# Final output drain: turning x back, copying it to the staging tile and storing it, shared among more engines and PSUM banks

A Trainium2 kernel in raw Bass, reviewed for correctness before it was run.

## The reference

~~~python
import jax, jax.numpy as jnp
from jax import lax
import numpy as np
D_MODEL = 1024
BATCH = 1
SEQ = 512
DEPTH = 2
A_WIDTH = 512
A_GROUPS = 8
A_CHUNK = 128
B_HEADS = 8
B_NOPE = 64
B_ROPE = 32
B_VDIM = 64
B_QK = B_NOPE + B_ROPE
B_Q_LORA = 384
B_KV_LORA = 256
Q_BLOCK = 128
ROPE_BASE = 10000.0
C_HEADS = 8
C_DK = 64
C_DV = 64
C_CONV = 4
C_CHUNK = 64
C_QKV = C_HEADS * (2 * C_DK + C_DV)
C_Z = C_HEADS * C_DV
N_BRANCH = 3
BRANCH_WIDTH = 512
D_FF = 4 * D_MODEL
EPS = 1e-6
SPLIT_SIZES = (A_WIDTH, A_WIDTH, B_Q_LORA, B_KV_LORA, B_ROPE, C_QKV, C_Z, C_HEADS, C_HEADS, N_BRANCH * D_MODEL)
D_IN = 2 * A_WIDTH + B_Q_LORA + B_KV_LORA + B_ROPE + C_QKV + C_Z + 2 * C_HEADS + N_BRANCH * D_MODEL
kernel_name = "hybrid_gated_gmlp_mla_deltanet"
def rms_norm(x, g):
    xf = x.astype(jnp.float32)
    y = xf * lax.rsqrt(jnp.mean(xf * xf, axis=-1, keepdims=True) + EPS)
    return (y * g.astype(jnp.float32)).astype(x.dtype)
def l2_normalize(x):
    xf = x.astype(jnp.float32)
    return xf * lax.rsqrt(jnp.sum(xf * xf, axis=-1, keepdims=True) + EPS)
def rope_tables(positions):
    half = B_ROPE // 2
    inv_freq = 1.0 / (ROPE_BASE ** (jnp.arange(half, dtype=jnp.float32) / half))
    ang = positions.astype(jnp.float32)[..., None] * inv_freq
    return jnp.cos(ang)[:, :, None, :], jnp.sin(ang)[:, :, None, :]
def rope_tail(x, cos, sin):
    half = B_ROPE // 2
    x_pass = x[..., :B_NOPE]
    x1 = x[..., B_NOPE:B_NOPE + half].astype(jnp.float32)
    x2 = x[..., B_NOPE + half:].astype(jnp.float32)
    rot = jnp.concatenate([x1 * cos - x2 * sin, x1 * sin + x2 * cos], axis=-1)
    return jnp.concatenate([x_pass, rot.astype(x.dtype)], axis=-1)
def spatial_gating_branch(a_u, a_v, sgu_norm_g, w_s, b_s):
    b, s, _ = a_u.shape
    n = s // A_CHUNK
    u = jax.nn.gelu(a_u, approximate=False)
    v = rms_norm(jax.nn.gelu(a_v, approximate=False), sgu_norm_g)
    vg = v.reshape(b, n, A_CHUNK, A_GROUPS, A_WIDTH // A_GROUPS)
    tril = jnp.tril(jnp.ones((A_CHUNK, A_CHUNK), dtype=bool))
    w = jnp.where(tril[None], w_s, jnp.zeros_like(w_s))
    sv = jnp.einsum('gts,bnsgc->bntgc', w, vg) + b_s.T[:, :, None]
    return u * sv.reshape(b, s, A_WIDTH)
def causal_block_attention(q, k, v):
    b, s, h, dq = q.shape
    nb = s // Q_BLOCK
    qb = q.reshape(b, nb, Q_BLOCK, h, dq).transpose(1, 0, 2, 3, 4)
    key_pos = jnp.arange(s)
    scale = dq ** -0.5
    def one_block(args):
        q_blk, i = args
        q_pos = i * Q_BLOCK + jnp.arange(Q_BLOCK)
        sc = jnp.einsum('bqhd,bkhd->bhqk', q_blk, k, preferred_element_type=jnp.float32) * scale
        sc = jnp.where(key_pos[None, :] <= q_pos[:, None], sc, -jnp.inf)
        p = jax.nn.softmax(sc, axis=-1)
        return jnp.einsum('bhqk,bkhv->bqhv', p.astype(v.dtype), v)
    out = lax.map(one_block, (qb, jnp.arange(nb)))
    return out.transpose(1, 0, 2, 3, 4).reshape(b, s, h, v.shape[-1])
def mla_branch(q_lat, kv_lat, k_rope, cos, sin, q_lat_norm_g, w_q_up, kv_lat_norm_g, w_kv_up, q_norm_g, k_norm_g):
    b, s, _ = q_lat.shape
    q = (rms_norm(q_lat, q_lat_norm_g) @ w_q_up).reshape(b, s, B_HEADS, B_QK)
    kv = (rms_norm(kv_lat, kv_lat_norm_g) @ w_kv_up).reshape(b, s, B_HEADS, B_NOPE + B_VDIM)
    k_nope, v = kv[..., :B_NOPE], kv[..., B_NOPE:]
    k = jnp.concatenate([k_nope, jnp.broadcast_to(k_rope[:, :, None, :], (b, s, B_HEADS, B_ROPE))], axis=-1)
    q = rope_tail(rms_norm(q, q_norm_g), cos, sin)
    k = rope_tail(rms_norm(k, k_norm_g), cos, sin)
    o = causal_block_attention(q, k, v)
    return o.reshape(b, s, B_HEADS * B_VDIM)
def causal_depthwise_conv(x, w):
    c = x.shape[-1]
    return lax.conv_general_dilated(x, w[:, None, :].astype(x.dtype), window_strides=(1,),
                                    padding=[(C_CONV - 1, 0)], dimension_numbers=('NWC', 'WIO', 'NWC'),
                                    feature_group_count=c)
def chunked_gated_delta_rule(q, k, v, g, beta):
    b, s, h, dk = q.shape
    dv = v.shape[-1]
    n = s // C_CHUNK
    q = q * (dk ** -0.5)
    def chunk(x):
        return x.reshape(b, n, C_CHUNK, h, -1).transpose(0, 3, 1, 2, 4)
    qc, kc, vc = chunk(q), chunk(k), chunk(v)
    gc = jnp.cumsum(g.reshape(b, n, C_CHUNK, h).transpose(0, 3, 1, 2), axis=-1)
    bc = beta.reshape(b, n, C_CHUNK, h).transpose(0, 3, 1, 2)
    tril = jnp.tril(jnp.ones((C_CHUNK, C_CHUNK), dtype=bool))
    strict = jnp.tril(jnp.ones((C_CHUNK, C_CHUNK), dtype=bool), -1)
    diff = gc[..., :, None] - gc[..., None, :]
    decay = jnp.exp(jnp.where(tril, diff, -jnp.inf))
    k_beta = kc * bc[..., None]
    v_beta = vc * bc[..., None]
    lower = jnp.where(strict, jnp.einsum('bhncd,bhnsd->bhncs', k_beta, kc) * decay, 0.0)
    a_mat = lower + jnp.eye(C_CHUNK, dtype=lower.dtype)
    rhs = jnp.concatenate([v_beta, k_beta * jnp.exp(gc)[..., None]], axis=-1)
    sol = lax.linalg.triangular_solve(a_mat, rhs, left_side=True, lower=True, unit_diagonal=True)
    u, w = sol[..., :dv], sol[..., dv:]
    intra = jnp.where(tril, jnp.einsum('bhncd,bhnsd->bhncs', qc, kc) * decay, 0.0)
    xs = tuple(jnp.moveaxis(t, 2, 0) for t in (qc, kc, u, w, intra, gc))
    def step(state, inp):
        q_i, k_i, u_i, w_i, a_i, g_i = inp
        v_new = u_i - jnp.einsum('bhck,bhkv->bhcv', w_i, state)
        o = (jnp.einsum('bhck,bhkv->bhcv', q_i * jnp.exp(g_i)[..., None], state)
             + jnp.einsum('bhcs,bhsv->bhcv', a_i, v_new))
        g_last = g_i[..., -1]
        state = (state * jnp.exp(g_last)[..., None, None]
                 + jnp.einsum('bhck,bhcv->bhkv', k_i * jnp.exp(g_last[..., None] - g_i)[..., None], v_new))
        return state, o
    state0 = jnp.zeros((b, h, dk, dv), dtype=jnp.float32)
    _, o = lax.scan(step, state0, xs)
    return o.transpose(1, 0, 3, 2, 4).reshape(b, s, h, dv)
def gated_deltanet_branch(c_qkv, c_z, c_b, c_a, conv_w, a_log, dt_bias, o_norm_g):
    b, s, _ = c_qkv.shape
    qkv = jax.nn.silu(causal_depthwise_conv(c_qkv, conv_w))
    q, k, v = jnp.split(qkv, [C_HEADS * C_DK, 2 * C_HEADS * C_DK], axis=-1)
    q = l2_normalize(q.reshape(b, s, C_HEADS, C_DK))
    k = l2_normalize(k.reshape(b, s, C_HEADS, C_DK))
    v = v.reshape(b, s, C_HEADS, C_DV).astype(jnp.float32)
    beta = jax.nn.sigmoid(c_b.astype(jnp.float32))
    g = -jnp.exp(a_log.astype(jnp.float32)) * jax.nn.softplus(c_a.astype(jnp.float32) + dt_bias.astype(jnp.float32))
    o = chunked_gated_delta_rule(q, k, v, g, beta)
    o = rms_norm(o, o_norm_g) * jax.nn.silu(c_z.reshape(b, s, C_HEADS, C_DV).astype(jnp.float32))
    return o.reshape(b, s, C_HEADS * C_DV).astype(c_qkv.dtype)
def setup_inputs(seed: int = 0) -> dict:
    key = jax.random.key(seed)
    ks = jax.random.split(key, 24)
    f32 = jnp.float32
    def nrm(k, shape, scale):
        return jax.random.normal(k, shape, f32) * scale
    def gain(k, shape):
        return 1.0 + 0.02 * jax.random.normal(k, shape, f32)
    x = jax.random.normal(ks[0], (BATCH, SEQ, D_MODEL), f32)
    offset = jax.random.randint(ks[1], (BATCH, 1), 0, 4096, dtype=jnp.int32)
    positions = offset + jnp.arange(SEQ, dtype=jnp.int32)[None, :]
    dt = jnp.exp(jax.random.uniform(ks[15], (DEPTH, C_HEADS), f32) * (jnp.log(0.1) - jnp.log(0.001)) + jnp.log(0.001))
    return {
        "x": x,
        "positions": positions,
        "norm1_g": gain(ks[2], (DEPTH, D_MODEL)),
        "w_in": nrm(ks[3], (DEPTH, D_MODEL, D_IN), D_MODEL ** -0.5),
        "sgu_norm_g": gain(ks[4], (DEPTH, A_WIDTH)),
        "w_spatial": nrm(ks[5], (DEPTH, A_GROUPS, A_CHUNK, A_CHUNK), A_CHUNK ** -0.5),
        "b_spatial": gain(ks[6], (DEPTH, A_GROUPS, A_CHUNK)),
        "q_lat_norm_g": gain(ks[7], (DEPTH, B_Q_LORA)),
        "w_q_up": nrm(ks[8], (DEPTH, B_Q_LORA, B_HEADS * B_QK), B_Q_LORA ** -0.5),
        "kv_lat_norm_g": gain(ks[9], (DEPTH, B_KV_LORA)),
        "w_kv_up": nrm(ks[10], (DEPTH, B_KV_LORA, B_HEADS * (B_NOPE + B_VDIM)), B_KV_LORA ** -0.5),
        "q_norm_g": gain(ks[11], (DEPTH, B_QK)),
        "k_norm_g": gain(ks[12], (DEPTH, B_QK)),
        "conv_w": nrm(ks[13], (DEPTH, C_CONV, C_QKV), C_CONV ** -0.5),
        "a_log": jnp.log(jax.random.uniform(ks[14], (DEPTH, C_HEADS), f32, 1.0, 16.0)),
        "dt_bias": dt + jnp.log(-jnp.expm1(-dt)),
        "o_norm_g": gain(ks[16], (DEPTH, C_DV)),
        "w_branch": nrm(ks[17], (DEPTH, N_BRANCH, BRANCH_WIDTH, D_MODEL), BRANCH_WIDTH ** -0.5),
        "w_out": nrm(ks[18], (DEPTH, D_MODEL, D_MODEL), D_MODEL ** -0.5),
        "norm2_g": gain(ks[19], (DEPTH, D_MODEL)),
        "w_ff1": nrm(ks[20], (DEPTH, D_MODEL, D_FF), D_MODEL ** -0.5),
        "w_ff2": nrm(ks[21], (DEPTH, D_FF, D_MODEL), D_FF ** -0.5),
    }
def reference(x, positions, norm1_g, w_in, sgu_norm_g, w_spatial, b_spatial, q_lat_norm_g, w_q_up,
              kv_lat_norm_g, w_kv_up, q_norm_g, k_norm_g, conv_w, a_log, dt_bias, o_norm_g,
              w_branch, w_out, norm2_g, w_ff1, w_ff2):
    b, s, d = x.shape
    cos, sin = rope_tables(positions)
    split_points = [int(c) for c in np.cumsum(SPLIT_SIZES)[:-1]]
    for l in range(DEPTH):
        h = rms_norm(x, norm1_g[l])
        proj = h @ w_in[l]
        a_u, a_v, q_lat, kv_lat, k_rope, c_qkv, c_z, c_b, c_a, gates = jnp.split(proj, split_points, axis=-1)
        y_a = spatial_gating_branch(a_u, a_v, sgu_norm_g[l], w_spatial[l], b_spatial[l])
        y_b = mla_branch(q_lat, kv_lat, k_rope, cos, sin, q_lat_norm_g[l], w_q_up[l],
                         kv_lat_norm_g[l], w_kv_up[l], q_norm_g[l], k_norm_g[l])
        y_c = gated_deltanet_branch(c_qkv, c_z, c_b, c_a, conv_w[l], a_log[l], dt_bias[l], o_norm_g[l])
        branches = jnp.stack([y_a, y_b, y_c], axis=2)
        y = jnp.einsum('bsnc,ncd->bsnd', branches, w_branch[l])
        gate = jax.nn.sigmoid(gates.reshape(b, s, N_BRANCH, d))
        merged = jnp.einsum('bsnd,bsnd->bsd', gate, y)
        x = x + merged @ w_out[l]
        h2 = rms_norm(x, norm2_g[l])
        x = x + jnp.square(jax.nn.relu(h2 @ w_ff1[l])) @ w_ff2[l]
    return x
_drawn_inputs = setup_inputs
def setup_inputs(seed=0):
    import zlib
    import numpy as np
    out = dict(_drawn_inputs(seed))
    spreads = {}
    factors = {'norm1_g': 2.69,
     'sgu_norm_g': 8.0,
     'b_spatial': 6.48,
     'q_lat_norm_g': 8.0,
     'kv_lat_norm_g': 8.0,
     'q_norm_g': 8.0,
     'k_norm_g': 8.0,
     'o_norm_g': 6.561}
    for name, (base, spread) in spreads.items():
        noise = np.random.default_rng([zlib.crc32(name.encode()), seed]).standard_normal(out[name].shape)
        drawn = base * np.exp(spread * noise) if base else spread * noise
        out[name] = __import__('jax').numpy.asarray(drawn.astype(out[name].dtype))
    for name, factor in factors.items():
        out[name] = (out[name] * factor).astype(out[name].dtype)
    return out
~~~

## The kernel before

This version passed the check below.

Parts that the change does not touch are left out, as marked.

~~~python
from contextlib import ExitStack
import numpy as np
import concourse.bass as bass
from concourse import mybir
F32 = mybir.dt.float32
F32R = mybir.dt.float32r
I32 = mybir.dt.int32
ALU = mybir.AluOpType
ACT = mybir.ActivationFunctionType
AX = mybir.AxisListType
P = 128
DEPTH = 2
SEQ = 512
D = 1024
TT = SEQ // P
KD = D // P
A_WIDTH, A_GROUPS = 512, 8
HEADS = 8
PAIRS = HEADS // 2
NOPE, ROPE, VDIM = 64, 32, 64
QK = NOPE + ROPE
Q_LORA, KV_LORA = 384, 256
CHUNK, CDIM = 64, 64
CHUNKS = SEQ // CHUNK
CONV = 4
FF = 4 * D
EPS = 1e-6
ROPE_BASE = 10000.0
NEG = -1.0e30
A_U, A_V = 0, 512
Q_LAT = 1024
KV_LAT = Q_LAT + Q_LORA
K_ROPE = KV_LAT + KV_LORA
C_Q = K_ROPE + ROPE
C_K, C_V = C_Q + 512, C_Q + 1024
C_Z = C_Q + 1536
C_B = C_Z + 512
C_A = C_B + HEADS
GATES = C_A + HEADS
D_IN = GATES + 3 * D
MISC_A, MISC_B, MISC_ROPE = 0, 32, 64
def chains(step):
    return [(par, step - par) for par in range(2) if 0 <= step - par < CHUNKS]
TILES = (
# ... lines 45 to 51 left out
TILE_NO = {t: n for n, t in enumerate(TILES)}
# ... lines 53 to 66 left out
UNITS = unit_order()
UNIT_NO = {u: n for n, u in enumerate(UNITS)}
U = len(UNITS)
UCOLS = 1024
RAW, RING = 2, 4
FF0 = UNIT_NO[("ff1", 0)]
assert U % RING == 0 and FF0 % RING == 0
CST = {}
# ... lines 75 to 79 left out
NCST = _at
NCST_F32 = CST["pair"][0]
LOW, STACK = 32, 32 + HEADS
FRONT, BACK = 1664, 160
PRM = {}
# ... lines 85 to 89 left out
NPRM = _at
ROUND = 1.5 * 2.0 ** 23
TWO_PI = (6.28125, 8117 * 2.0 ** -22, 2 * np.pi - 6.28125 - 8117 * 2.0 ** -22)
ROPE_STEPS = 16
# ... lines 94 to 122 left out
def hybrid_trunk(nc, stream, params, x, positions, constants, out):
    with ExitStack() as ctx:
        def sb(name, shape, dt=F32):
            return ctx.enter_context(nc.sbuf_tensor(name, shape, dt))
        def sem(name):
            return ctx.enter_context(nc.semaphore(name))
# ... lines 129 to 148 left out
        def at(kib, name, shape, dt=F32):
            with ExitStack() as below:
                if kib:
                    below.enter_context(nc.sbuf_tensor(f"below_{name}", [P, kib * 256], F32))
                return below.enter_context(nc.sbuf_tensor(name, shape, dt))
        tile2 = [P, 2, SEQ]
        selin = at(32, "selin", [STACK, (PAIRS + HEADS) * P])
        xT, merged = at(0, "xT", [P, KD, SEQ]), at(16, "merged", [P, KD, SEQ])
        xin, ost = at(16, "xin", [P, TT, D]), at(64, "ost", [P, TT, D])
        acc, rl = at(96, "acc", [P, SEQ]), at(98, "rl", [P, SEQ])
        bHi, bLo = at(32, "bHi", [P, 4, SEQ], F32R), at(40, "bLo", [P, 4, SEQ], F32R)
# ... lines 160 to 194 left out
        ps = ctx.enter_context(nc.psum_tensor("ps", [P, 8, 512], F32))
        def c(name, i=0, n=None, parts=P):
            a, b = CST[name]
            return cst[0:parts, a + i * (n or 0):(a + (i + 1) * n if n else b)]
        def p(name, i=None, parts=P):
            a, b = PRM[name]
            return prm[0:parts, a:b] if i is None else prm[0:parts, a + i:a + i + 1]
        ident = c("ident")
        const_zero, tri_done = sem("const_zero"), sem("tri_done")
        ident_in, tables_in, consts_done = sem("ident_in"), sem("tables_in"), sem("consts_done")
# ... lines 205 to 231 left out
        on_done, o_token_turned = sem("on_done"), sem("o_token_turned")
        z_scaled, gate_scaled = sem("z_scaled"), sem("gate_scaled")
        z_ready, oval_ready, bval_ready = sem("z_ready"), sem("oval_ready"), sem("bval_ready")
        b_hi, b_lo = sem("b_hi"), sem("b_lo")
        y_read, m_ready, m_hi, m_lo = sem("y_read"), sem("m_ready"), sem("m_hi"), sem("m_lo")
        lsq_ready, lsq_step, lsq_copied, lsq_turned = sem("lsq_ready"), sem("lsq_step"), sem("lsq_copied"), sem("lsq_turned")
        lat_stat = sem("lat_stat")
        lat_hi, lat_lo, kr_turned, kr_copied = sem("lat_hi"), sem("lat_lo"), sem("kr_turned"), sem("kr_copied")
        kr_placed = sem("kr_placed")
        rope_tables, qk_scaled, row_max_done = sem("rope_tables"), sem("qk_scaled"), sem("row_max_done")
        rope_first, rope_high, rope_second = sem("rope_first"), sem("rope_high"), sem("rope_second")
        up_done, up_copied, qkss_ready = sem("up_done"), sem("up_copied"), sem("qkss_ready")
        qk_root = sem("qk_root")
        qkr_ready, qk_ready, qk_turned, qk_copied_a = sem("qkr_ready"), sem("qk_ready"), sem("qk_turned"), sem("qk_copied_a")
        qk_copied_v = sem("qk_copied_v")
        score_done, scale_negated, prob_done, pT_done = sem("score_done"), sem("scale_negated"), sem("prob_done"), sem("pT_done")
        pT_copied, pv_done, pinv_ready, prob_scaled = sem("pT_copied"), sem("pv_done"), sem("pinv_ready"), sem("prob_scaled")
        asq_added = sem("asq_added")
        asq_ready, asq_step, ainv_ready, av_scaled = sem("asq_ready"), sem("asq_step"), sem("ainv_ready"), sem("av_scaled")
        au_ready, av_ready = sem("au_ready"), sem("av_ready")
        av_turned, vtok_ready, wsp_masked, wsp_turned = sem("av_turned"), sem("vtok_ready"), sem("wsp_masked"), sem("wsp_turned")
        wsp_copied, sv_done = sem("wsp_copied"), sem("sv_done")
        sums_full, x_added, relu_done = sem("sums_full"), sem("x_added"), sem("relu_done")
        f_hi, f_lo, fsq_step = sem("f_hi"), sem("f_lo"), sem("fsq_step")
        out_turned, ost_copied, out_stored = sem("out_turned"), sem("ost_copied"), sem("out_stored")
        vector_step, scalar_step = sem("vector_step"), sem("scalar_step")
        bank_read = [sem(f"bank_read{bank}") for bank in range(2)]
        per = PerLayer
        def bank_of(n):
            return ps[:, n % 2]
        def tile_bank(layer, n):
            return ps[:, 9 - n] if layer == 0 and 2 <= n <= 4 else bank_of(n)
        def probs(h):
            return (prob if h % 4 < 2 else probV)[:, h % 2]
        def turned_probs(h):
            return probT[:, h % 6] if h % 6 < 4 else probU[:, h % 6 - 4]
        def sums_bank(d):
            return ps[:, 2 + d % 6]
        block = ctx.enter_context(nc.Block())
        @block.sync
        def _(sp):
            def load_unit(n, slot):
                sp.dma_start(wraw[:, slot], stream[bass.ds(n, 1)].rearrange("a p n -> p (a n)")
                             ).then_inc(raw_loaded[slot], 16)
            for part in range(4):
                cols = np.s_[part * 256:(part + 1) * 256]
                sp.dma_start(xin[:, :, cols], x[:, cols].rearrange("(t p) d -> p t d", p=P)).then_inc(x_in[part], 16)
                if part == 1:
                    for slot in range(RAW):
                        load_unit(slot, slot)
            sp.dma_start(cst[:, P:], constants[:, P:NCST_F32]).then_inc(tables_in, 16)
            sp.dma_start(posi[:], positions).then_inc(tables_in, 16)
            sp.dma_start(selin[:], constants[0:STACK, CST["pair"][0]:CST["sel"][1]]).then_inc(tables_in, 16)
            sp.dma_start(prm[:, PRM["bsp"][0]:], params[0][:, PRM["bsp"][0]:]).then_inc(tables_in, 16)
            with sp.Fori(1, DEPTH * U // RAW) as turn:
                n = turn * RAW
                for slot in range(RAW):
                    sp.wait_ge(unit_split, n + slot - RAW + 1)
                    load_unit(n + slot, slot)
        @block.gpsimd
        def _(pool):
            def high(slot, loads):
                pool.wait_ge(raw_loaded[slot % RAW], 16 * loads)
                pool.sem_inc(split_begun, 1)
                nc.gpsimd.tensor_scalar(wHi[:, slot], wraw[:, slot % RAW], 1.0, 0.0, ALU.mult, ALU.add).then_inc(unit_high, 1)
            def low(slot, done_before):
                pool.wait_ge(unit_high, done_before + 1)
                nc.gpsimd.tensor_tensor(wLo[:, slot], wraw[:, slot % RAW], wHi[:, slot].bitcast(F32),
                                        ALU.subtract).then_inc(unit_split, 1)
            def split(slot, loads, done_before):
                high(slot, loads)
                low(slot, done_before)
            for slot in range(RAW):
                high(slot, 1)
            for slot in range(RAW):
                low(slot, slot)
            for slot in range(RAW, RING):
                split(slot, slot // RAW + 1, slot)
            with pool.Fori(1, DEPTH * U // RING) as turn:
                n = turn * RING
                for slot in range(RING):
                    pool.wait_ge(unit_done, n + slot - RING + 1)
                    split(slot, turn * (RING // RAW) + (slot // RAW + 1), n + slot)
        @block.tensor
        def _(pe):
            pe.wait_ge(ident_in, 16)
            for layer in range(DEPTH):
                mm = nc.tensor.matmul
                def S(n):
                    return ps[:, 2 + n]
                def passes(o, l, lc, r, rc, start, stop):
                    (lh, ll), (rh, rl) = l, r
                    mm(o, lh[lc], rh[rc], start=start, stop=False)
                    mm(o, lh[lc], rl[rc], start=False, stop=False)
                    return mm(o, ll[lc], rh[rc], start=False, stop=stop)
                def turn_x(columns):
                    for d in columns:
# ... lines 329 to 334 left out
                        for t in range(TT):
                            last = nc.tensor.transpose(sums_bank(d)[:, t * P:(t + 1) * P], xin[:, t, d * P:(d + 1) * P], ident)
                        last.then_inc(x_turned, 1)
                def sum_stream(norm):
                    pe.wait_ge(acc_step, 7 * norm + 7)
                    pe.wait_ge(tables_in, 64)
                    mm(S(2), c("ones"), acc[:], start=True, stop=True).then_inc(stat_summed, 1)
                def wide_sums(d2s, b, unit, done, norm):
                    half, kk = d2s
                    slot = unit % RING
                    pe.wait_ge(unit_split, layer * per.unit_split + done)
                    for dd in range(4):
                        d = 4 * half + dd
                        if kk == 0 and d == 6:
                            pe.wait_ge(x_added, layer * per.x_added + norm[1] + 1)
                        if kk == 0 and d == 7:
                            pe.wait_ge(x_added, layer * per.x_added + norm[1] + 2)
                        if kk == 0 and d == 6 and norm[0] is not None:
                            pe.wait_ge(sq_ready, 8 * norm[0] + 1)
                        if kk == 0 and d == 7 and norm[0] is not None:
                            pe.wait_ge(acc_step, 7 * norm[0] + 1)
                        for i in range(2):
                            k, w = 2 * kk + i, i * 512 + dd * P
                            last = passes(sums_bank(d), (wHi, wLo), np.s_[:, slot, w:w + P], (fHi[b], fLo[b]), np.s_[:, k], k == 0, k == 7)
                        if kk == 3 and dd < 3:
                            last.then_inc(sums_full, 1)
                    last.then_inc(unit_done, 1)
                def turn_out(d):
                    pe.wait_ge(x_added, layer * per.x_added + 32 + d + 1)
                    if d >= 2:
                        pe.wait_ge(ost_copied, d - 1)
                    for t in range(TT):
                        last = nc.tensor.transpose(bank_of(d)[:, t * P:(t + 1) * P], xT[:, d, t * P:(t + 1) * P], ident)
                    last.then_inc(out_turned, 1)
                def project(tile, steps=range(KD)):
                    n, u = TILE_NO[tile], UNIT_NO[tile]
                    if steps[0] == 0:
                        if layer == 0 and n in (5, 6):
                            pe.wait_ge(bank_read[n % 2], 1)
                        elif n >= 7 or layer and n >= 2:
                            pe.wait_ge(bank_read[n % 2], layer * per.bank_read + n // 2)
                        pe.wait_ge(unit_split, layer * per.unit_split + u + 1)
                    slot = u % RING
                    for k in steps:
                        if n == 0:
                            pe.wait_ge(h_lo, layer * per.h_lo + k + 1)
                        last = passes(tile_bank(layer, n), (wHi, wLo), np.s_[:, slot, k * P:(k + 1) * P], (hHi, hLo), np.s_[:, k], k == 0, k == KD - 1)
                    if steps[-1] == KD - 1:
                        last.then_inc(unit_done, 1)
                def high_step(slot, k):
                    pe.wait_ge(unit_high, slot + 1)
                    pe.wait_ge(h_lo, k + 1)
                    mm(bank_of(slot), wHi[:, slot, k * P:(k + 1) * P], hHi[:, k], start=k == 0, stop=False)
                    mm(bank_of(slot), wHi[:, slot, k * P:(k + 1) * P], hLo[:, k], start=False, stop=False)
                def low_step(slot, k):
                    pe.wait_ge(unit_split, slot + 1)
                    last = mm(bank_of(slot), wLo[:, slot, k * P:(k + 1) * P], hHi[:, k], start=False, stop=k == KD - 1)
                    if k == KD - 1:
                        last.then_inc(unit_done, 1)
# ... lines 394 to 398 left out
                def turn_keys():
                    pe.wait_ge(ksum_copied, layer * per.ksum_copied + 1)
                    for t in range(TT):
                        last = nc.tensor.transpose(S(3)[:, t * P:(t + 1) * P], ksum[:, t * P:(t + 1) * P], ident)
                    last.then_inc(ksum_turned, 1)
                def sum_squares(i):
# ... lines 405 to 412 left out
                def turn_decay():
                    pe.wait_ge(decay_rows, layer * per.decay_rows + 1)
                    for t in range(TT):
                        last = nc.tensor.transpose(S(1)[:, t * STACK:(t + 1) * STACK], xrow[0:STACK, t * P:(t + 1) * P],
                                                   c("ident", parts=STACK)[:, 0:STACK])
                    last.then_inc(g_turned, 1)
                def cumulate():
# ... lines 420 to 426 left out
                def turn_rows():
                    pe.wait_ge(rows_split, layer * per.rows_split + 1)
                    for kind, turned in enumerate((a_turned, c_turned)):
                        for t in range(TT):
                            last = nc.tensor.transpose(S(3 + kind)[0:STACK, t * P:(t + 1) * P], absplit[:, kind, t].bitcast(F32), ident)
                        last.then_inc(turned, 1)
                def exponents(tt, par):
# ... lines 434 to 457 left out
                def prep(tt):
# ... lines 459 to 466 left out
                    for j in range(PAIRS):
                        last = nc.tensor.transpose(S(pair)[:, j * P:(j + 1) * P], kqT[:, 0, j, ts], ident)
                    last.then_inc(k_turned, 1)
                    for j in range(PAIRS):
                        last = nc.tensor.transpose(S(pair + 1)[:, j * P:(j + 1) * P], vT[:, j, ts], ident)
                    last.then_inc(v_turned, 1)
                def spread_rows(n):
# ... lines 474 to 853 left out
        def _(act):
# ... lines 855 to 857 left out
            def stream_high(norm, ready, count):
# ... lines 859 to 864 left out
                for d in range(KD):
                    act.wait_ge(ready, count + d + 1)
                    nc.scalar.activation(hHi[:, d], sums_bank(d), ACT.Copy, scale=p(gain, d))
                    nc.scalar.copy(xT[:, d], sums_bank(d)).then_inc(x_copied, 1)
                    if d:
                        square(d - 1)
                square(KD - 1)
            def stream_root(norm):
                act.wait_ge(stat_summed, norm + 1)
                nc.scalar.activation(rl[:], ps[:, 4], ACT.Ln, bias=epsb[:], scale=1.0 / D).then_inc(rl_done, 1)
                act.wait_ge(rl_done, norm + 1)
                nc.scalar.activation(rstdT[:], rl[:], ACT.Exp, scale=-0.5).then_inc(rstd_ready, 1)
            def store_stream(norm):
                act.wait_ge(x_copied, 8 * norm + 8)
                act.dma_start(out.rearrange("(p a) d -> p (a d)", p=P), xT[:].rearrange("p k s -> p (k s)")).then_inc(x_stored, 16)
            stream_high(0, x_turned, 0)
            store_stream(0)
# ... lines 882 to 884 left out
            for ch in range(2):
# ... lines 886 to 888 left out
                nc.scalar.copy(inclr[64 * ch:64 * ch + 64], c("incl")[64 * ch:64 * ch + 64, 64 * ch:64 * ch + 64])
            nc.scalar.copy(identr[:], ident).then_inc(consts_done, 1)
            steps = Steps()
            for layer in range(DEPTH):
# ... lines 893 to 899 left out
                def branch_gates(br, first, after=None):
                    gate = sg if first else sg2
                    for d in range(KD):
# ... lines 903 to 905 left out
                        if n >= 2:
                            act.wait_ge(y_read, layer * per.y_read + n - 1)
                        f(gate[:, d % 2], bank_of(TILE_NO[tile]), ACT.Sigmoid).then_inc(bank_read[TILE_NO[tile] % 2], 1)
                        if after:
                            after(d)
                        if first == 2 and d >= 1:
                            act.wait_ge(m_ready, layer * per.m_ready + d)
                            nc.scalar.copy(fHi[0][:, d - 1], merged[:, d - 1]).then_inc(m_hi, 1)
                    if first == 2:
                        act.wait_ge(m_ready, layer * per.m_ready + 8)
                        nc.scalar.copy(fHi[0][:, 7], merged[:, 7]).then_inc(m_hi, 1)
                act.wait_ge(x_stored, layer * per.x_stored + 16)
                def take_conv(i):
# ... lines 919 to 923 left out
                    if i < 8:
# ... lines 925 to 928 left out
                        if i == 4:
                            nc.scalar.copy(ksum[:], S(0)).then_inc(ksum_copied, 1)
                def chunk_exps(tt):
                    for m in (2 * tt, 2 * tt + 1):
# ... lines 933 to 984 left out
                def take_z(j):
                    n = TILE_NO[("z", j)]
                    act.wait_ge(z_scaled, layer * per.z_scaled + j + 1)
                    f(szz[:, j], bank_of(n), ACT.Silu).then_inc(bank_read[n % 2], 1)
                    if j == 3:
                        act.wait_ge(bank_read[n % 2], layer * per.bank_read + n // 2 + 1)
# ... lines 991 to 998 left out
                act.wait_ge(kr_turned, layer * per.kr_turned + 1)
                nc.scalar.copy(krope[:], S(4)[:, 0:TT * ROPE].rearrange("p (t r) -> p t r", t=TT)).then_inc(kr_copied, 1)
                take_z(0)
                act.wait_ge(lsq_step, layer * per.lsq_step + 1)
                nc.scalar.copy(lsums[:, 0:SEQ], S(2))
                nc.scalar.copy(lsums[:, SEQ:], S(3)[:, 0:P]).then_inc(lsq_copied, 1)
                take_z(1)
                for hf in range(2):
# ... lines 1007 to 1026 left out
                for hf in range(2):
                    for ch in range(2):
                        rows = np.s_[64 * ch:64 * ch + 32]
                        act.wait_ge(corner_done, layer * per.corner_done + 2 * hf + ch + 1)
                        nc.scalar.copy(gated[rows, 2 * hf:2 * hf + 2, 0, :, 32:64],
                                       S((4 + 2 * hf + ch) % 6)[rows].rearrange("p (t h s) -> p t h s", t=2, h=HEADS)).then_inc(corner_placed, 1)
                def square_o(tt):
# ... lines 1034 to 1040 left out
                def copy_output(step):
                    act.wait_ge(o_done, layer * per.o_done + step + 1)
                    for par, m in chains(step):
                        rows = np.s_[64 * (m % 2):64 * (m % 2) + 64]
                        ins = nc.scalar.copy(o_tm[rows, m // 2].rearrange("p (j q v) -> p j q v", j=PAIRS, q=2)[:, :, par],
                                             S(step % 2)[rows, 0:256].rearrange("p (j v) -> p j v", j=PAIRS))
                    ins.then_inc(o_copied, 1)
                    if step and step % 2 == 0:
                        square_o(step // 2 - 1)
                for step in range(CHUNKS + 1):
                    rows = np.s_[0:64] if step == 0 else np.s_[64:128] if step == CHUNKS else np.s_[0:128]
                    act.wait_ge(tr_done, layer * per.tr_done + step + 1)
                    nc.scalar.copy(vnew[rows, step % 2].rearrange("p j v -> p (j v)"), S(2)[rows, 256:512]).then_inc(vnew_done, 1)
                    if step in (4, 6, 8):
                        root_o((step - 4) // 2)
# ... lines 1056 to 1058 left out
                act.wait_ge(oval_ready, layer * per.oval_ready + 3)
                nc.scalar.copy(bHi[early], oval[early]).then_inc(b_hi, 1)
                act.wait_ge(oval_ready, layer * per.oval_ready + 4)
                nc.scalar.copy(bHi[final], oval[final]).then_inc(b_hi, 1)
                def latent_high(j):
                    if j < 5:
# ... lines 1065 to 1092 left out
                def copy_heads(m):
                    act.wait_ge(qk_turned, layer * per.qk_turned + m + 1)
                    dst, gain = (khT, p("kgt", 0, QK)) if m < 4 else (qhT, p("qgt", 0, QK))
                    f(dst[0:QK, 2 * m % 8:2 * m % 8 + 2], ps[0:QK, 2 + 2 * (m % 2):4 + 2 * (m % 2)], ACT.Copy, scale=gain).then_inc(qk_copied_a, 1)
                heads_scale(1, 0)
                act.wait_ge(qkr_ready, layer * per.qkr_ready + 1)
# ... lines 1099 to 1108 left out
                def outputs_high(i):
                    act.wait_ge(pv_done, layer * per.pv_done + 2 * i + 2)
                    nc.scalar.copy(bHi[:, :, i * P:(i + 1) * P], S(4 + i % 2).rearrange("p (j n) -> p j n", j=4)).then_inc(b_hi, 1)
                def scale_probs(n):
                    w = (n // 8 + 1) * P
# ... lines 1114 to 1145 left out
                for g in range(2):
                    act.wait_ge(wsp_turned, layer * per.wsp_turned + g + 1)
                    nc.scalar.copy(wspT[:, 4 * g:4 * g + 4].rearrange("p g n -> p (g n)"), S(1 + g)).then_inc(wsp_copied, 1)
                act.wait_ge(score_done, layer * per.score_done + 32)
                act.dma_start(xT[:].rearrange("p k s -> p (k s)"), out.rearrange("(p a) d -> p (a d)", p=P)).then_inc(x_loaded, 16)
                branch_gates(1, 1)
                act.wait_ge(unit_done, layer * per.unit_done + UNIT_NO[("y1", 3)] + 1)
                for j in range(4):
                    act.wait_ge(bval_ready, layer * per.bval_ready + j + 1)
                    nc.scalar.copy(bHi[:, j], aval[:, j]).then_inc(b_hi, 1)
                branch_gates(0, 2)
                stream_high(2 * layer + 1, x_added, layer * per.x_added)
                stream_root(2 * layer + 1)
                if layer < DEPTH - 1:
                    act.wait_ge(h_lo, (layer + 1) * per.h_lo)
                    act.dma_start(prm[:], params[layer + 1]).then_inc(prm_loaded, 16)
                for q in range(4):
                    for n in range(8):
                        act.wait_ge(relu_done, layer * per.relu_done + 8 * q + n + 1)
                        if n == 0:
                            act.wait_ge(unit_done, layer * per.unit_done + q * 16 + (FF0 - 16))
                        f(fHi[q % 2][:, n], relu[:, n % 2], ACT.Square).then_inc(f_hi, 1)
                if layer < DEPTH - 1:
                    stream_high(2 * layer + 2, x_added, layer * per.x_added + 32)
                    store_stream(2 * layer + 2)
                    stream_root(2 * layer + 2)
                else:
                    for d in range(KD):
                        act.wait_ge(out_turned, d + 1)
                        nc.scalar.copy(ost[:, :, d * P:(d + 1) * P], bank_of(d).rearrange("p (t n) -> p t n", t=TT)).then_inc(ost_copied, 1)
                        if d in (3, 5, 7):
                            act.wait_ge(ost_copied, d + 1)
                            cols = np.s_[(0 if d == 3 else (d - 1) * P):(d + 1) * P]
                            act.dma_start(out[:, cols].rearrange("(t p) d -> p t d", p=P), ost[:, :, cols]).then_inc(out_stored, 16)
            act.wait_ge(x_stored, 16 * DEPTH)
            act.wait_ge(prm_loaded, 16 * DEPTH)
            act.wait_ge(out_stored, 48)
        @block.vector
        def _(dve):
            turns, steps = Steps(), Steps()
            nc.vector.memset(headr[:].bitcast(F32), 0.0)
            nc.vector.memset(pairr[:].bitcast(F32), 0.0).then_inc(const_zero, 1)
            nc.vector.memset(slope[:], -1.0)
            nc.vector.memset(sgn[LOW:], -1.0)
            nc.vector.memset(sgn[0:LOW], 1.0)
            nc.vector.memset(epsb[:], EPS)
            nc.vector.memset(epsb64[:], CDIM * EPS)
            nc.vector.memset(epsqk[:], QK * EPS)
            def sums_ready(d, full, done):
                if d % 4 < 3:
                    dve.wait_ge(sums_full, full + d // 4 * 3 + d % 4 + 1)
                else:
                    dve.wait_ge(unit_done, done + d // 4 * 4 + 4)
            def stream_low(norm, full, done):
                gain = "g2" if norm % 2 else "g1"
                def low(d):
                    dve.wait_ge(x_copied, 8 * norm + d + 1)
                    nc.vector.scalar_tensor_tensor(hLo[:, d], sums_bank(d), p(gain, d), hHi[:, d].bitcast(F32), ALU.mult, ALU.subtract).then_inc(h_lo, 1)
# ... lines 1204 to 1210 left out
                for d in range(KD):
                    if norm:
                        sums_ready(d, full, done)
                        nc.vector.tensor_tensor(sums_bank(d), sums_bank(d), xT[:, d], ALU.add).then_inc(x_added, 1)
                    if d:
                        low(d - 1)
# ... lines 1217 to 1254 left out
            for layer in range(DEPTH):
                tt_, ts_, stt = nc.vector.tensor_tensor, nc.vector.tensor_scalar, nc.vector.scalar_tensor_tensor
                def S(n):
                    return ps[:, 2 + n]
                def scaled(o, tile):
                    dve.wait_ge(unit_done, layer * per.unit_done + UNIT_NO[tile] + 1)
                    return tt_(o, bank_of(TILE_NO[tile]), rstdT[:], ALU.mult)
                def take(o, tile):
                    scaled(o, tile).then_inc(bank_read[TILE_NO[tile] % 2], 1)
                def branch_merge(br, first, after=None, finished=None):
                    gate = sg if first else sg2
                    for d in range(KD):
                        if d % 2 == 0:
                            for gate_d in (d, d + 1):
                                tile = (f"gate{br}", gate_d)
                                scaled(bank_of(TILE_NO[tile]), tile).then_inc(gate_scaled, 1)
                        n = TILE_NO[(f"gate{br}", d)]
                        dve.wait_ge(bank_read[n % 2], layer * per.bank_read + n // 2 + 1)
# ... lines 1273 to 1291 left out
                dve.wait_ge(unit_done, layer * per.unit_done + UNIT_NO[("misc", 0)] + 1)
                b0 = bank_of(0)
                dve.wait_ge(rstd_ready, layer * per.rstd_ready + 1)
                stt(xrow[0:STACK], b0[0:STACK], sgn[:], rstdT[0:STACK], ALU.mult, ALU.mult).then_inc(vector_step, 1)
# ... lines 1296 to 1387 left out
                def scale_z(j):
                    scaled(bank_of(TILE_NO[("z", j)]), ("z", j)).then_inc(z_scaled, 1)
                xt = ps[:, 2:4].rearrange("p b (j i) -> p (b j) i", j=16)
                heads_of = lambda g, kind: gated[32 * g:32 * g + 32, :, kind, :, 32 * (g % 2):32 * (g % 2) + 32]
# ... lines 1392 to 1401 left out
                dve.wait_ge(lanes_zero, layer * per.lanes_zero + 1)
                nc.vector.memset(ps[:, 2:4].rearrange("p b n -> p (b n)")[:, ::33], 1.0).then_inc(lanes_set, 1)
                token_rows(0)
                take_lat(1)
# ... lines 1406 to 1516 left out
                def rotate(x, o, scratch, other, table, order):
# ... lines 1518 to 1525 left out
                    dve.wait_ge(rope_second, layer * per.rope_second + order + 1)
                    return tt_(o2, scratch[1], other, ALU.add)
                def rotate_queries(half):
                    hd = np.s_[4 * half:4 * half + 4]
# ... lines 1530 to 1572 left out
                for m in (5, 6):
                    dve.wait_ge(qk_turned, layer * per.qk_turned + m + 1)
                    ts_(qhT[0:QK, 2 * m - 8:2 * m - 6], ps[0:QK, 2 + 2 * (m % 2):4 + 2 * (m % 2)], p("qgt", 0, QK), None,
                        ALU.mult).then_inc(qk_copied_v, 1)
                dve.wait_ge(scale_negated, layer * per.scale_negated + 1)
# ... lines 1578 to 1642 left out
                for q in range(4):
                    for n in range(8):
                        seen = 8 * q + n
                        dve.wait_ge(unit_done, layer * per.unit_done + q * 16 + (FF0 + n + 1))
                        if seen == 0:
                            dve.wait_ge(rstd_ready, layer * per.rstd_ready + 2)
                            dve.wait_ge(x_copied, (layer + 1) * per.x_copied)
                        if seen >= 2:
                            dve.wait_ge(f_lo, layer * per.f_lo + seen - 1)
                        stt(relu[:, n % 2], bank_of(n), 0.0, rstdT[:], ALU.max, ALU.mult).then_inc(relu_done, 1)
                        dve.wait_ge(relu_done, layer * per.relu_done + seen + 1)
                        tt_(bank_of(n), relu[:, n % 2], relu[:, n % 2], ALU.mult).then_inc(fsq_step, 1)
                        dve.wait_ge(fsq_step, layer * per.fsq_step + seen + 1)
                        dve.wait_ge(f_hi, layer * per.f_hi + seen + 1)
                        tt_(fLo[q % 2][:, n], bank_of(n), fHi[q % 2][:, n].bitcast(F32), ALU.subtract).then_inc(f_lo, 1)
                    if q == 3 and layer < DEPTH - 1:
                        zero_rows()
                    full, done = layer * per.sums_full + 6 * q + 6, layer * per.unit_done + q * 16 + FF0 + 8
                    if q == 3 and layer < DEPTH - 1:
                        stream_low(2 * layer + 2, full, done)
                    else:
                        for d in range(KD):
                            sums_ready(d, full, done)
                            tt_(xT[:, d], xT[:, d], sums_bank(d), ALU.add).then_inc(x_added, 1)
def shape_constants():
    t = np.zeros((P, NCST), np.float32)
    def put(name, a):
        a = np.asarray(a, np.float32)
        t[:a.shape[0], CST[name][0]:CST[name][0] + a.reshape(a.shape[0], -1).shape[1]] = a.reshape(a.shape[0], -1)
    i, m = np.arange(P)[:, None], np.arange(P)[None, :]
    same = (i // CHUNK) == (m // CHUNK)
    put("ident", i == m)
    put("incl", np.where(same & (i <= m), 0.0, NEG))
    put("strict", np.where(same & (i < m), 0.0, NEG))
    put("level", np.stack([np.where((i // (2 * s) == m // (2 * s)) & (i // s % 2 == 0) & (m // s % 2 == 1), -1.0, 0.0)
                           for s in (1, 2, 4, 8, 16, 32)], 1))
    h8, h = np.arange(HEADS)[:, None, None], np.arange(HEADS)[None, :, None]
    twice = lambda a: np.concatenate([a, np.zeros((LOW - HEADS,) + a.shape[1:], bool), a])
    put("sel", twice(np.broadcast_to(h8 == h, (HEADS, HEADS, P))))
    j = np.arange(PAIRS)[None, :, None]
    put("pair", twice(h8 == 2 * j + np.arange(P)[None, None, :] // 64))
    put("ind", np.arange(8)[None, None, :] == 2 * j + np.arange(P)[:, None, None] // 64)
    put("block", same)
    put("ones", np.ones((P, P)))
    put("reset", np.broadcast_to(np.arange(SEQ)[None] % CHUNK != 0, (P, SEQ)))
    put("causal", np.where(m <= i, 0.0, NEG))
    put("tril", m <= i)
    half = ROPE // 2
    freq = (np.float32(1) / (np.float32(ROPE_BASE) ** (np.arange(half, dtype=np.float32) / np.float32(half)))).astype(np.float32)
    put("freq", np.broadcast_to(freq, (P, half)))
    return t
def lay_out_weights(w_in, w_q_up, w_kv_up, w_branch, w_out, w_ff1, w_ff2):
    stream = np.zeros((DEPTH * U, P, UCOLS), np.float32)
    at_col = {"q": C_Q, "k": C_K, "v": C_V, "z": C_Z, "lat": Q_LAT, "av": A_V, "au": A_U}
    def tiles(w, k0, nk, c0, n):
        return w[k0 * P:(k0 + nk) * P, c0:c0 + n].reshape(nk, P, n).transpose(1, 0, 2)
    for l in range(DEPTH):
        for u, (kind, i) in enumerate(UNITS):
# ... lines 1701 to 1724 left out
            dst[:, :t.shape[1] * t.shape[2]] = t.reshape(P, -1)
    return stream
def lay_out_params(norm1_g, sgu_norm_g, w_spatial, b_spatial, q_lat_norm_g, kv_lat_norm_g, q_norm_g, k_norm_g,
                   conv_w, a_log, dt_bias, o_norm_g, norm2_g):
# ... lines 1729 to 1731 left out
    for l in range(DEPTH + 1):
# ... lines 1733 to 1747 left out
        put(l, "wsp", w_spatial[src].transpose(1, 0, 2).reshape(P, -1))
    return t
def kernel(x, positions, norm1_g, w_in, sgu_norm_g, w_spatial, b_spatial, q_lat_norm_g, w_q_up,
           kv_lat_norm_g, w_kv_up, q_norm_g, k_norm_g, conv_w, a_log, dt_bias, o_norm_g,
# ... lines 1752 to 1764 left out
    args = [nc.dram_tensor(n, v.shape, mybir.dt.from_np(v.dtype), kind="ExternalInput").ap() for n, v in arrays.items()]
    out = nc.dram_tensor("out", (SEQ, D), F32, kind="ExternalOutput").ap()
    hybrid_trunk(nc, args[0], args[1], args[2], args[3], args[4], out)
    r = run_bass_kernel_spmd(nc, [arrays], core_ids=[0])
    return r.results[0]["out"].reshape(1, SEQ, D)
~~~

## The change

The change shortens the tail of the kernel after the last feed-forward block. Column blocks 6 and 7 are transposed into the PSUM banks 4 and 5, which the feed-forward sums no longer need, so those transposes need not wait for earlier copies. VectorE takes the copies of blocks 5 and 6 into `ost`, counted by the new `ost_moved`, while ScalarE keeps blocks 0 to 4 and 7. The last two stores are issued by the sync engine, so ScalarE need not stop to issue them.

~~~diff
--- before.py
+++ after.py
@@ -252,9 +252,9 @@
         av_turned, vtok_ready, wsp_masked, wsp_turned = sem("av_turned"), sem("vtok_ready"), sem("wsp_masked"), sem("wsp_turned")
         wsp_copied, sv_done = sem("wsp_copied"), sem("sv_done")
         sums_full, x_added, relu_done = sem("sums_full"), sem("x_added"), sem("relu_done")
         f_hi, f_lo, fsq_step = sem("f_hi"), sem("f_lo"), sem("fsq_step")
-        out_turned, ost_copied, out_stored = sem("out_turned"), sem("ost_copied"), sem("out_stored")
+        out_turned, ost_copied, ost_moved, out_stored = sem("out_turned"), sem("ost_copied"), sem("ost_moved"), sem("out_stored")
         vector_step, scalar_step = sem("vector_step"), sem("scalar_step")
         bank_read = [sem(f"bank_read{bank}") for bank in range(2)]
         per = PerLayer
         def bank_of(n):
@@ -264,8 +264,10 @@
         def probs(h):
             return (prob if h % 4 < 2 else probV)[:, h % 2]
         def turned_probs(h):
             return probT[:, h % 6] if h % 6 < 4 else probU[:, h % 6 - 4]
+        def turn_bank(d):
+            return ps[:, (0, 1, 0, 1, 0, 1, 4, 5)[d]]
         def sums_bank(d):
             return ps[:, 2 + d % 6]
         block = ctx.enter_context(nc.Block())
         @block.sync
@@ -287,8 +289,12 @@
                 n = turn * RAW
                 for slot in range(RAW):
                     sp.wait_ge(unit_split, n + slot - RAW + 1)
                     load_unit(n + slot, slot)
+            for d, copied in ((4, 5), (6, 6)):
+                sp.wait_ge(ost_copied, copied)
+                sp.wait_ge(ost_moved, copied - 4)
+                sp.dma_start(out[:, d * P:(d + 2) * P].rearrange("(t p) d -> p t d", p=P), ost[:, :, d * P:(d + 2) * P]).then_inc(out_stored, 16)
         @block.gpsimd
         def _(pool):
             def high(slot, loads):
                 pool.wait_ge(raw_loaded[slot % RAW], 16 * loads)
@@ -360,12 +366,12 @@
                             last.then_inc(sums_full, 1)
                     last.then_inc(unit_done, 1)
                 def turn_out(d):
                     pe.wait_ge(x_added, layer * per.x_added + 32 + d + 1)
-                    if d >= 2:
+                    if 2 <= d < 6:
                         pe.wait_ge(ost_copied, d - 1)
                     for t in range(TT):
-                        last = nc.tensor.transpose(bank_of(d)[:, t * P:(t + 1) * P], xT[:, d, t * P:(t + 1) * P], ident)
+                        last = nc.tensor.transpose(turn_bank(d)[:, t * P:(t + 1) * P], xT[:, d, t * P:(t + 1) * P], ident)
                     last.then_inc(out_turned, 1)
                 def project(tile, steps=range(KD)):
                     n, u = TILE_NO[tile], UNIT_NO[tile]
                     if steps[0] == 0:
@@ -1169,15 +1175,14 @@
                     stream_high(2 * layer + 2, x_added, layer * per.x_added + 32)
                     store_stream(2 * layer + 2)
                     stream_root(2 * layer + 2)
                 else:
-                    for d in range(KD):
+                    for d in (0, 1, 2, 3, 4, 7):
                         act.wait_ge(out_turned, d + 1)
-                        nc.scalar.copy(ost[:, :, d * P:(d + 1) * P], bank_of(d).rearrange("p (t n) -> p t n", t=TT)).then_inc(ost_copied, 1)
-                        if d in (3, 5, 7):
-                            act.wait_ge(ost_copied, d + 1)
-                            cols = np.s_[(0 if d == 3 else (d - 1) * P):(d + 1) * P]
-                            act.dma_start(out[:, cols].rearrange("(t p) d -> p t d", p=P), ost[:, :, cols]).then_inc(out_stored, 16)
+                        nc.scalar.copy(ost[:, :, d * P:(d + 1) * P], turn_bank(d).rearrange("p (t n) -> p t n", t=TT)).then_inc(ost_copied, 1)
+                        if d == 3:
+                            act.wait_ge(ost_copied, 4)
+                            act.dma_start(out[:, 0:4 * P].rearrange("(t p) d -> p t d", p=P), ost[:, :, 0:4 * P]).then_inc(out_stored, 16)
             act.wait_ge(x_stored, 16 * DEPTH)
             act.wait_ge(prm_loaded, 16 * DEPTH)
             act.wait_ge(out_stored, 48)
         @block.vector
@@ -1663,8 +1668,11 @@
                     else:
                         for d in range(KD):
                             sums_ready(d, full, done)
                             tt_(xT[:, d], xT[:, d], sums_bank(d), ALU.add).then_inc(x_added, 1)
+                        for d in (5, 6):
+                            dve.wait_ge(out_turned, d + 1)
+                            nc.vector.tensor_copy(ost[:, :, d * P:(d + 1) * P], turn_bank(d).rearrange("p (t n) -> p t n", t=TT)).then_inc(ost_moved, 1)
 def shape_constants():
     t = np.zeros((P, NCST), np.float32)
     def put(name, a):
         a = np.asarray(a, np.float32)
~~~

## The check

The check is the build for the chip, then a run in the instruction-level simulator with its race detector on. The run must end, and the outputs must be finite and agree with the reference within bounds. The ways it can end:

A. it passes
B. a data race: two accesses to the same memory (SBUF, PSUM or DRAM) that nothing orders, a PSUM bank conflict among them
C. a semaphore race: a wait that different increments can meet, or an increment or clear that is not ordered with a wait and can change what the wait sees
D. deadlock or hang: instructions wait on each other for ever, whether the build finds the cycle, the simulator stops, or the run times out
E. NaN or inf turns up in an output or on the way
F. wrong values: finite, but they differ from the reference by more than the check allows
G. a read of memory that was never written or still holds another tile's data, or an access out of bounds
H. the build refuses the kernel: no space, an operand or instruction that the hardware rules do not allow, or a check of the builder such as low-precision accumulation
I. the chip stops the program with an error

## The review, before the run

**PSUM banks.** `turn_bank` gives 0,1,0,1,0,1,4,5.
- Blocks 2 to 5 wait for `ost_copied >= d - 1`. ScalarE copies 0, 1, 2, 3 first, so each value names the copy that last read the bank.
- Bank 4 is `sums_bank(2)` and bank 5 is `sums_bank(3)`. Blocks 6 and 7 wait for `x_added` at 32 + 7 and 32 + 8. The adds run in order, so the d = 2 and d = 3 reads are over.
- The sums for d = 6 and 7 are in banks 2 and 3, so there is no clash.
- The concurrent copies read different banks: block 4 from bank 0, 5 from bank 1, 6 from bank 4, 7 from bank 5.

**Stores.**
- The first sync store needs `ost_copied` 5 (block 4) and `ost_moved` 1 (block 5).
- The second needs `ost_copied` 6 (block 7) and `ost_moved` 2 (block 6).
- Three stores add 48 to `out_stored`, and `act.wait_ge(out_stored, 48)` needs them all.
- Their columns 0–511, 512–767 and 768–1023 are disjoint.
- The earlier use of `out` as scratch comes before them through `out_turned` and `ost_copied`.

**Shapes.** Both sides of the new `tensor_copy` are [128, 4, 128] fp32, PSUM to SBUF, which VectorE may do.

**Semaphores.** One more is allocated. The total is not visible, but the visible lists and the omitted lines suggest well under 256.

**Where the new VectorE copies stand.** This place deserves the least trust. The loop `for d in (5, 6):` is in the `else:` of `if q == 3 and layer < DEPTH - 1:`, inside `for q in range(4)` and `for layer in range(DEPTH)`. That branch is not "the last layer's last quarter". It is taken for every (layer, q) except (0, 3):
- layer 0, q = 0, 1, 2;
- layer 1, q = 0, 1, 2, 3.

The old body, the residual add, belonged in all seven trips. The copies belong only in (1, 3). ScalarE's matching code is outside its `q` loop, under an `else:` that tests only the layer, so the two branches do not mean the same.

Trace layer 0, q = 0. VectorE does its eight relu steps (`relu_done` = 8) and eight adds. It then meets `dve.wait_ge(out_turned, d + 1)` with d = 5, so it waits for 6.

Only `turn_out` raises `out_turned`. Its callers are not shown, but its own wait settles the matter:
- It needs `x_added >= layer * per.x_added + 32 + d + 1`.
- The 32 is 8 adds after the merge plus 24 from q = 0, 1, 2.
- VectorE alone raises `x_added`, and in layer 0 it has reached 16.
- Even with `layer` 0, `turn_out(0)` needs 33. In layer 1, where the absolute `ost_copied` counts place it, the need is higher still.

The other engines then run dry:
- ScalarE waits for `relu_done` 9 at q = 1, n = 0.
- TensorE cannot get the q = 1 activations for its wide sums, so `unit_done` stops.
- GpSimd waits for `unit_done` before it refills the ring.
- Sync waits for `unit_split` inside its loop and never reaches the new stores.

No engine can release VectorE. The cycle is VectorE on `out_turned`, TensorE on VectorE's activations and `x_added`.

If the wait did not stop it, `ost_moved` would reach 14 instead of 2, and `ost` would be written during the feed-forward. The hang comes first. The accesses up to that point are the ones of the version that passed, so no race or wrong value should show earlier. A guard such as `if layer == DEPTH - 1 and q == 3`, or moving the copies after the `q` loop for the last layer, would cure it.

Chances: A 2%, B 1%, C 1%, D 93%, E 0.5%, F 0.5%, G 0.5%, H 1%, I 0.5%.

Forecast: D

## The result

The version deadlocked.

~~~text
DeadlockException: Deadlock detected!
simulate(): machine quiescent with 7 timeline(s) still parked — deadlock:
  core 0 I-10917: parked on SemWait { wait: SyncWait { sync_type: semaphore, id: 243, ant_name: Some("relu_done"), wait_mode: sem_ge_imm, wait_value: Some(9), wait_reg: None }, receive_overhead_ns: 4 }
  core 0 I-13026: parked on SemWait { wait: SyncWait { sync_type: semaphore, id: 247, ant_name: Some("out_turned"), wait_mode: sem_ge_imm, wait_value: Some(6), wait_reg: None }, receive_overhead_ns: 7 }
  core 0 I-13028: parked on DeviceAcquire { device: Engine { engine: DVE, component: WAIT_STAGE }, role: OTHER, parts: DeviceParts { mask: 65535, mode: 0 } }
  core 0 I-13030: parked on DeviceAcquire { device: Engine { engine: DVE, component: WAIT_STAGE }, role: OTHER, parts: DeviceParts { mask: 65535, mode: 0 } }
  core 0 I-14767: parked on SemWait { wait: SyncWait { sync_type: semaphore, id: 116, ant_name: Some("unit_split"), wait_mode: sem_ge_reg, wait_value: None, wait_reg: Some("SP_tmp_69") }, receive_overhead_ns: 0 }
  core 0 I-14771: parked on SemWait { wait: SyncWait { sync_type: semaphore, id: 117, ant_name: Some("unit_done"), wait_mode: sem_ge_reg, wait_value: None, wait_reg: Some("Pool_tmp_148") }, receive_overhead_ns: 8 }
  core 0 I-3994: parked on SemWait { wait: SyncWait { sync_type: semaphore, id: 245, ant_name: Some("f_lo"), wait_mode: sem_ge_imm, wait_value: Some(9), wait_reg: None }, receive_overhead_ns: 12 }
  Core 0: PE waits for DVE, DVE waits for PE.
  The program has branches, so an instruction said to be still to come may never run.
  Core 0: PE is stuck at I-3994 (EventSemaphore, just before kernel.py:330): f_lo (Sem245) is 8 and must be >= 9. DVE I-13036 (TensorTensor, kernel.py:1662) would add 1, but comes 6 instructions after I-13026, where DVE is stuck; 55 more instructions would add to it.
  Core 0: DVE is stuck at I-13026 (TensorCopy, kernel.py:1674): out_turned (Sem247) is 0 and must be >= 6. PE I-10055 (Matmult, kernel.py:373) would add 1, but comes 5639 instructions after I-3994, where PE is stuck; 7 more instructions would add to it.
  Core 0: SP is stuck at I-14767 (FusedRegOps, just before kernel.py:276): unit_split (Sem116) is 102 and must be >= 103. PL I-137 (TensorTensor, kernel.py:305) adds 1 on each pass of its loop, and PL is stuck in that loop at I-14771; 3 more instructions would add to it.
[cut]
~~~

## Why

The fault is where VectorE's two copies stand. The lines `for d in (5, 6):`, `dve.wait_ge(out_turned, d + 1)` and the `tensor_copy` to `ost` are in the `else:` of `if q == 3 and layer < DEPTH - 1:`. That `else:` is inside `for q in range(4)`. It runs for q = 0, 1, 2 of layer 0 and for all four q of layer 1, seven trips in all. The old body, the residual add, belonged in each trip. The copies belong only in layer 1, q = 3.

Take layer 0, q = 0.

- VectorE does eight relu, square and low-part steps, which leave `f_lo` at 8. The tool prints "f_lo (Sem245) is 8".
- It then does the eight adds into `xT`. These need the q = 0 sums, so TensorE has finished those sums.
- Next in VectorE's order is the copy with d = 5, which waits for `out_turned` to reach 6. The tool prints "out_turned (Sem247) is 0 and must be >= 6".
- The q = 1 steps, which would raise `f_lo` to 9, come after that copy in VectorE's order.

In TensorE's order the wait for `f_lo` 9 comes first. The transposes of `turn_out`, which alone raise `out_turned`, come much later: "comes 5639 instructions after I-3994, where PE is stuck". TensorE therefore waits for work behind VectorE's copy, and VectorE's copy waits for work behind TensorE's wait. The tool states it as "PE waits for DVE, DVE waits for PE".

The other waits follow from this pair. ScalarE is parked on `relu_done` 9, which is its q = 1, n = 0 wait (8 * 1 + 0 + 1). GpSimd waits on `unit_done` to refill the weight ring. Sync waits on `unit_split`, still inside its load loop and before the new stores.

The count alone also shows it. `turn_out(0)` needs `x_added` of at least 33 even if `layer` is 0. In the lines shown VectorE alone adds to it, and it stands at 8 + 8 = 16 after q = 0 of layer 0. The message counts eight instructions that add to `out_turned`, one per block d, so the transposes are run for one layer only.

No repair is shown. The smallest is to put `if q == 3:` around the copy loop. Inside that `else:`, q = 3 can only be the last layer. Not run. It removes the cause: the copies then follow all 32 steps of the last layer and its last adds. By the lines shown no cycle remains. Apart from the adds, transposes 2 to 5 wait only for ScalarE's copies of blocks 0 to 3, and those copies wait only for transposes 0 to 3.

`turn_bank`, the changed wait in `turn_out`, ScalarE's shorter list and the two sync stores did not cause the hang. No run shown reached them. The evidence does not settle whether they are free of races and give right values once the copies are moved.

## On a chip

Yes, by the code: VectorE and TensorE would wait on semaphores that only the other can raise, so the kernel would never end. The Trainium skill's page "Debugging Trainium Hangs" lists an unsatisfiable set of semaphore waits as a cause of kernel hangs and describes the execution timeout that follows. No chip run is shown.

## The review in hindsight

The review was right in letter and in cause. The step that decided it was to expand the `else:` into its (layer, q) trips: "It is taken for every (layer, q) except (0, 3)". It then compared `x_added` at 16 with the 33 that `turn_out(0)` needs. It also named ScalarE's wait for `relu_done` 9, which the tool printed, and saw that TensorE would lack the q = 1 activations.

One side remark, "well under 256" for the semaphores, is not settled by the output and says little about the room left. The printed ids run in the order of the `sem` calls: `relu_done` 243, `f_lo` 245, `out_turned` 247. If that continues, the last `bank_read` has id 254, close to the 256 hardware semaphores per NeuronCore that the Trainium skill's page "Trainium Architecture — The Big Picture" gives. Where the kernel's own ids start is not shown, so its count may still be well under 256. The program reached the simulator, so this did no harm here.

## What to carry to other kernels

When code is added to an `else:`, write out every loop trip that takes the branch; the opposite of "last quarter and not the last layer" is not "last quarter of the last layer". Before one engine waits on a later phase's semaphore, check that the engine that raises it does not first need something further down the waiting engine's own program. Comparing the counter's value at that trip with the value needed can show such a cycle without a run.
